# A change to a kernel

A Trainium2 kernel in Tile. Each change is traced through the code before it is run; then its result is given, and at the end why.

## The inputs

From the reference program:

~~~python
D_MODEL = 2048
BATCH = 1
SEQ = 512
DEPTH = 1
MEM_LEN = 256
MIX_W = D_MODEL
LRU_W = MIX_W // 4
LRU_BLOCKS = 4
LRU_CONV = 4
LRU_C = 8.0
ML_W = 3 * MIX_W // 8
ML_HEADS = 4
ML_DH = ML_W // ML_HEADS
ML_QKV_BLOCK = 4
ML_CONV = 4
ML_CHUNK = 128
MO_W = MIX_W - LRU_W - ML_W
MO_HEADS = 6
MO_DH = MO_W // MO_HEADS
MOBA_BLOCK = 256
MOBA_TOPK = 3
MOBA_Q_CHUNK = 16
XA_HEADS = 4
XA_DH = 128
XA_W = XA_HEADS * XA_DH
RMS_EPS = 1e-6
LN_EPS = 1e-5
NEG_INF = -1e30
SPLIT_SIZES = (LRU_W, LRU_W, ML_W, ML_W, ML_W, ML_HEADS, ML_HEADS, MO_W, MO_W, MO_W, MO_W)
IN_COLS = sum(SPLIT_SIZES)
SPLIT_POINTS = tuple(int(v) for v in np.cumsum(SPLIT_SIZES)[:-1])
N_MEM = 256
EPS = 1e-6
NEG = -1e30
POOL_WINDOWS = (2, 4, 8, 16)
POOL_GROUPS = 4
POOL_GW = D_MODEL // 8
POOL_W = POOL_GROUPS * POOL_GW
SWA_CONFIGS = ((128, 1), (512, 4), (2048, 16))
SWA_GROUPS = 3
SWA_HPG = 4
SWA_HEADS = SWA_GROUPS * SWA_HPG
HEAD_DIM = 128
SWA_QKV = SWA_HEADS * HEAD_DIM
BLK = 128
GLA_HEADS = 4
def setup_inputs(seed=0):
    out = dict(first_inputs(seed))
    for name, value in second_inputs(seed + 1).items():
        if name != "x":
            out[name + "_2"] = value
    return out
def setup_inputs(seed=0):
    import zlib
    import numpy as np
    out = dict(_drawn_inputs(seed))
    spreads = {}
    factors = {'lru_ba': 8.0,
     'lru_bx': 8.0,
     'ml_conv_b': 3.846,
     'ml_bi': 8.0,
     'ml_norm_g': 5.972,
     'xa_norm_g': 8.0,
     'mem_norm_g': 8.0,
     'g_mem_2': 8.0,
     'pool_scale_2': 21.849,
     'w_alpha_2': 4.757,
     'b_alpha_2': 8.0,
     'g_gla_2': 8.0,
     'w_br_swa_2': 3.183}
    for name, (base, spread) in spreads.items():
        noise = np.random.default_rng([zlib.crc32(name.encode()), seed]).standard_normal(out[name].shape)
        drawn = base * np.exp(spread * noise) if base else spread * noise
        out[name] = jnp.asarray(drawn.astype(out[name].dtype))
    for name, factor in factors.items():
        out[name] = (out[name] * factor).astype(out[name].dtype)
    return out
~~~

## The kernel

This version passes the check below. Parts that the changes do not touch are left out, as marked.

~~~python
from contextlib import ExitStack
import concourse.bass as bass
import concourse.tile as tile
from concourse import mybir
from concourse.masks import make_identity
from concourse._compat import with_exitstack
F32 = mybir.dt.float32
F32R = mybir.dt.float32r
I32 = mybir.dt.int32
AF = mybir.ActivationFunctionType
ALU = mybir.AluOpType
AX = mybir.AxisListType
P = 128
T = 512
D = 2048
KD = 16
BIG = 1e30
ML_H = 4
ML_DH = 192
MO_H = 6
SWA_HPG = 4
MO_SLOPES = [2.0 ** (-2.0 * (i + 1)) for i in range(4)] + [2.0 ** (-1.0), 2.0 ** (-3.0)]
SWA_SLOPES = [2.0 ** (-8.0 * (i + 1) / 12.0) for i in range(12)]
ISQ128 = 128.0 ** -0.5
PAR = {}
# ... lines 26 to 32 left out
NPAR = _n
@with_exitstack
def kernel_body(ctx: ExitStack, tc: tile.TileContext, I: dict, out: bass.AP, dbg=None):
    nc = tc.nc
    dbg = dbg or {}
    cst = ctx.enter_context(tc.tile_pool(name="cst", bufs=1))
    wp = ctx.enter_context(tc.tile_pool(name="wp", bufs=2))
    hs = ctx.enter_context(tc.tile_pool(name="hs", bufs=1))
    io = ctx.enter_context(tc.tile_pool(name="io", bufs=2))
    dr = ctx.enter_context(tc.tile_pool(name="dr", bufs=1, space=bass.MemoryType.DRAM))
    lin = ctx.enter_context(tc.tile_pool(name="lin", bufs=3, space=bass.MemoryType.PSUM))
    mx = ctx.enter_context(tc.tile_pool(name="mx", bufs=3, space=bass.MemoryType.PSUM))
    tp = ctx.enter_context(tc.tile_pool(name="tp", bufs=2, space=bass.MemoryType.PSUM))
    LD = nc.sync
    ST = nc.sync
    def mxp():
        return mx.tile([P, T], F32, tag="mx", name="mx")
    def tpp():
        return tp.tile([P, T], F32, tag="tp", name="tp")
    ident = cst.tile([P, P], F32, name="ident")
    make_identity(nc, ident)
    ones = cst.tile([P, P], F32, name="ones")
    nc.vector.memset(ones, 1.0)
    par = cst.tile([P, NPAR], F32, name="par")
    LD.dma_start(par, I["cpar"])
    def pc(name, j=0, n=1):
        o = PAR[name][0] + j
        return par[:, o:o + n]
    hpar = cst.tile([P, 96], F32, name="hpar")
    HPO = {}
# ... lines 63 to 68 left out
    gg = cst.tile([P, KD], F32, name="gg")
    nc.vector.tensor_tensor(gg, pc("fin_g", 0, KD), pc("pre_g", 0, KD), op=ALU.mult)
    def hc(name, j):
        return hpar[:, HPO[name] + j:HPO[name] + j + 1]
    dm = cst.tile([P, T], F32, name="dm")
    nc.gpsimd.iota(dm, pattern=[[1, T]], base=-384, channel_multiplier=-1, allow_small_or_imprecise_dtypes=True)
    dw = cst.tile([P, 256], F32, name="dw")
# ... lines 76 to 79 left out
    d32 = cst.tile([P, P], F32, name="d32")
# ... lines 81 to 84 left out
    def reset_mask(pool, tag, parts, chunk, bufs=1):
        t = pool.tile([P, T], F32, tag=tag, name=f"r{chunk}", bufs=bufs)[:parts]
        nc.gpsimd.memset(t, 1.0)
        nc.gpsimd.memset(t.rearrange("p (a b) -> p a b", b=chunk)[:, :, 0:1], 0.0)
        return t
    def split_tiles():
        return (wp.tile([P, 1024], F32R, tag="whi", name="whi", bufs=2),
                wp.tile([P, 1024], F32R, tag="wlo", name="wlo", bufs=2))
    def split_w(src, n):
        hi, lo = split_tiles()
        split_to(hi[:, :n], lo[:, :n], src)
        return hi, lo
    def load_w(src):
        raw = wp.tile([P, 2048], F32, tag="raw", name="raw", bufs=3)
        LD.dma_start(raw[:, :src.shape[1]], src)
        return raw
    def split_to(hi, lo, src):
        nc.scalar.copy(hi, src)
        nc.vector.tensor_tensor(lo, src, hi.bitcast(F32), op=ALU.subtract)
    class Plain:
        def __init__(self, tiles, per=4):
            self.t, self.per = tiles, per
        def hi(self, kt):
            return self.t[kt // self.per][:, 0, kt % self.per]
        def lo(self, kt):
            return self.t[kt // self.per][:, 1, kt % self.per]
    def slot(i, shape, dt=F32, name="sl"):
        return hs.tile(shape, dt, tag=f"s{i}", name=f"{name}{i}")
    def plain(slots):
        return Plain([slot(i, [P, 2, 4, T], F32R, "h") if isinstance(i, int) else i for i in slots])
    def mm3(ps, whi, wlo, H, kt, first, last):
        nc.tensor.matmul(ps, whi, H.hi(kt), start=first, stop=False)
        nc.tensor.matmul(ps, whi, H.lo(kt), start=False, stop=False)
        nc.tensor.matmul(ps, wlo, H.hi(kt), start=False, stop=last)
    def linp():
        return lin.tile([P, T], F32, tag="lin", name="lin")
    def proj_T(units, nk, H, evac):
        ct = 0
        ps = None
        for u in units:
            raw = load_w(u)
            for hf in range(2):
                whi, wlo = split_w(raw[:, hf * 1024:(hf + 1) * 1024], 1024)
                for b in range(8):
                    kt = (hf * 8 + b) % nk
                    if kt == 0:
                        ps = linp()
                    s = slice(b * P, (b + 1) * P)
                    mm3(ps, whi[:, s], wlo[:, s], H, kt, kt == 0, kt == nk - 1)
                    if kt == nk - 1:
                        evac(ct, ps)
                        ct += 1
    def proj_K(units, H, k0, nk, evac):
        for ct in range(units.shape[0]):
# ... lines 139 to 141 left out
            while i < nk:
                n = min(nk - i, (nk + 1) // 2 if nk > 8 else nk)
                whi, wlo = split_w(raw[:, i * P:(i + n) * P], n * P)
                for b in range(n):
                    s = slice(b * P, (b + 1) * P)
                    mm3(ps, whi[:, s], wlo[:, s], H, k0 + i + b, i + b == 0, i + b == nk - 1)
                i += n
            evac(ct, ps)
    SM = ("M2", "M4", "M3", "M5", "M1", "M7", "M6")
    HSRC = {"M2": ("c", "d", ALU.add), "M4": ("d",), "M5": ("a", "b", ALU.add), "M3": ("a",),
            "M1": ("a", "d", ALU.add), "M7": ("b", "d", ALU.subtract), "M6": ("c", "a", ALU.subtract)}
    WSRC = {"M2": ("11",), "M4": ("21", "11", ALU.subtract), "M5": ("22",), "M3": ("12", "22", ALU.subtract),
            "M1": ("11", "22", ALU.add), "M7": ("21", "22", ALU.add), "M6": ("11", "12", ALU.add)}
    MDST = {"M1": (("11", 1.0), ("22", 1.0)), "M2": (("21", 1.0), ("22", -1.0)), "M3": (("12", 1.0), ("22", 1.0)),
            "M4": (("11", 1.0), ("21", 1.0)), "M5": (("11", -1.0), ("12", 1.0)), "M6": (("22", 1.0),), "M7": (("11", 1.0),)}
    class Combos:
        def __init__(self):
            self.t = {m: slot(i, [P, 2, 8, 256], F32R, "c") for i, m in enumerate(SM)}
        def fill(self, xs, m, buf):
            src = HSRC[m]
            for kg in range(2):
                h1, h2 = xs[kg], xs[kg + 2]
                part = {"a": h1[:, :, :256], "c": h1[:, :, 256:], "b": h2[:, :, :256], "d": h2[:, :, 256:]}
                ks = slice(4 * kg, 4 * kg + 4)
                hi, lo = self.t[m][:, 0, ks], self.t[m][:, 1, ks]
                if len(src) == 1:
                    v = part[src[0]]
                else:
                    v = buf(m, kg)
                    eng = nc.gpsimd if m in ("M1", "M7") and kg else nc.vector
                    eng.tensor_tensor(v, part[src[0]], part[src[1]], op=src[2])
                split_to(hi, lo, v)
        def put(self, k, h1, h2, buf):
            part = {"a": h1[:, :256], "c": h1[:, 256:], "b": h2[:, :256], "d": h2[:, 256:]}
            jobs = []
            for m in SM:
                src = HSRC[m]
                hi, lo = self.t[m][:, 0, k], self.t[m][:, 1, k]
                v = part[src[0]]
                if len(src) > 1:
                    v = buf()
                    nc.gpsimd.tensor_tensor(v, part[src[0]], part[src[1]], op=src[2])
                jobs.append((hi, lo, v))
            return jobs
        @staticmethod
        def scale(xs, g, rb):
            for j in range(4):
                for kg in (0, 2, 1, 3):
                    x, gc = xs[kg][:, j], g(4 * kg + j)
                    if j < 2:
                        nc.vector.scalar_tensor_tensor(x, x, gc, rb, op0=ALU.mult, op1=ALU.mult)
                    else:
                        nc.scalar.activation(x, x, AF.Copy, scale=gc)
                        eng = nc.gpsimd if kg else nc.vector
                        eng.tensor_tensor(x, x, rb, op=ALU.mult)
    def proj_S(units, C, fns, lead=None):
        for pr in range(0, len(units), 2):
            r1, r2 = load_w(units[pr]), load_w(units[pr + 1])
            part = {"11": r1[:, :1024], "21": r1[:, 1024:], "12": r2[:, :1024], "22": r2[:, 1024:]}
            ct = [io.tile([P, T], F32, tag="ev", name="ev", bufs=4) for _ in range(2)]
            cc = {f"{t + 1}{j + 1}": fns[pr + j].half(ct[j], t) for j in range(2) for t in range(2)}
            seen = set()
            f1, f2 = fns[pr].src, fns[pr + 1].src
            for m in SM:
                if lead:
                    lead(m)
                src = WSRC[m]
                whi, wlo = split_tiles()
                if len(src) == 1:
                    v = part[src[0]]
                else:
                    v = wp.tile([P, 1024], F32, tag="ws", name="ws")
                    nc.gpsimd.tensor_tensor(v, part[src[0]], part[src[1]], op=src[2])
                split_to(whi, wlo, v)
                ps = linp()[:, :256]
                h = C.t[m]
                for k in range(8):
                    s = slice(k * P, (k + 1) * P)
                    nc.tensor.matmul(ps, whi[:, s], h[:, 0, k], start=(k == 0), stop=False)
                    nc.tensor.matmul(ps, whi[:, s], h[:, 1, k], start=False, stop=False)
                    nc.tensor.matmul(ps, wlo[:, s], h[:, 0, k], start=False, stop=(k == 7))
                p1, p2 = f1(ps), f2(ps)
                for o, sg in MDST[m]:
                    dst, p = cc[o], p1 if o in ("11", "21") else p2
                    if o not in seen:
                        seen.add(o)
                        nc.scalar.activation(dst, p, AF.Copy, scale=sg)
                    else:
                        nc.vector.tensor_tensor(dst, dst, p, op=ALU.add if sg > 0 else ALU.subtract)
            for j in range(2):
                fns[pr + j].finish(ct[j])
    def narrow(raw, n, C, scratch):
        def pack(src, nm):
            t = scratch(nm, [P, 8, 2 * n], F32R)
            split_to(t[:, :, :n], t[:, :, n:], src)
            return t
        w1, w2 = raw[:, 0:8], raw[:, 8:16]
        df = scratch(4, [P, 2, 8, n], F32)
        nc.vector.tensor_tensor(df[:, 0], w1, w2, op=ALU.subtract)
        nc.vector.tensor_tensor(df[:, 1], w2, w1, op=ALU.subtract)
        ps = linp()
        for t, terms in enumerate((((df[:, 0], "M3"), (w2, "M5")), ((w1, "M2"), (df[:, 1], "M4")))):
            i = 0
            for src, m in terms:
                pk = pack(src, 2 * t + i // 16)
                for k in range(8):
                    for q in range(2):
                        nc.tensor.matmul(ps[:2 * n, t * 256:(t + 1) * 256], pk[:, k], C.t[m][:, q, k],
                                         start=(i == 0), stop=(i == 31))
                        i += 1
        return ps[:2 * n]
    def sub(units, a, b):
        return [units[i] for i in range(a, b)]
    scr = {}
    def spill(name, src, view=None):
        d = dr.tile([src.shape[0], T], F32, tag=name, name=name)
        scr[name] = d
        ST.dma_start(d, src)
        if name in dbg:
            nc.gpsimd.dma_start(dbg[name], src)
    def ev_tile():
        return io.tile([P, T], F32, tag="ev", name="ev", bufs=4)
    flip = [0]
    def copy_any(dst, src):
        flip[0] ^= 1
        if flip[0]:
            nc.scalar.copy(dst, src)
        else:
            nc.vector.tensor_copy(dst, src)
    rr = None
    def rescale(t):
        if rr is not None:
            nc.vector.tensor_tensor(t, t, rr, op=ALU.mult)
    def rescale_perm(t, perm):
        if rr is not None:
            tv = t if perm is None else t.rearrange("p (c l) -> p c l", c=perm)
            rv = rr if perm is None else rr.rearrange("p (l c) -> p c l", c=perm)
            nc.vector.tensor_tensor(tv, tv, rv, op=ALU.mult)
    class Raw:
        def __init__(self, name, perm=None):
            self.name, self.perm = name, perm
        def half(self, t, i):
            if self.perm is None:
                return t[:, i * 256:(i + 1) * 256]
            n = 256 // self.perm
            return t.rearrange("p (c l) -> p c l", c=self.perm)[:, :, i * n:(i + 1) * n]
        def src(self, ps):
            return ps if self.perm is None else ps.rearrange("p (l c) -> p c l", c=self.perm)
        def finish(self, t):
            rescale_perm(t, self.perm)
            spill(self.name, t)
    class Silu2(Raw):
        def finish(self, t):
            rescale(t)
            th = io.tile([P, T], F32, tag="th", name="th")
            nc.scalar.activation(th, t, AF.Tanh, scale=0.5)
            nc.vector.scalar_tensor_tensor(t, th, 1.0, t, op0=ALU.add, op1=ALU.mult)
            spill(self.name, t)
    class Tanh(Raw):
        def __init__(self, name, bias):
            super().__init__(name)
            self.bias = bias
        def finish(self, t):
            rescale(t)
            nc.scalar.activation(t, t, AF.Tanh, scale=0.5, bias=self.bias)
            spill(self.name, t)
    def ld_stage(src, n=T):
        t = io.tile([P, T], F32, tag="st", name="st")
        LD.dma_start(t[:, :n], src)
        return t
    def ld_mix(src, parts=P):
        t = mp.tile([P, T], F32, tag="mst", name="mst", bufs=2)[:parts]
        LD.dma_start(t, src)
        return t
    def y_tile():
        return mp.tile([P, T], F32, tag="yo", name="yo", bufs=2)
    class Sq:
        def __init__(self, pool, n=T, tag="acc", bufs=2, eng=None):
            self.n, self.c, self.late = n, 0, None
            self.eng = [eng] if eng else [nc.vector, nc.gpsimd]
            self.a = [pool.tile([P, T], F32, tag=tag, name="acc", bufs=bufs)[:, :n] for _ in self.eng]
        def flush(self):
            if self.late:
                k, q = self.late
                self.eng[k].tensor_tensor(self.a[k], self.a[k], q, op=ALU.add)
                self.late = None
        def add(self, src, scale=1.0, eng=None, late=False):
            self.flush()
            k = self.c % len(self.eng)
            if self.c < len(self.eng):
                nc.scalar.activation(self.a[k], src, AF.Square, scale=scale)
            else:
                q = io.tile([P, T], F32, tag="th", name="sq")[:, :self.n]
                if eng:
                    eng.tensor_tensor(q, src, src, op=ALU.mult)
                else:
                    nc.scalar.activation(q, src, AF.Square, scale=scale)
                self.late = k, q
                if not late:
                    self.flush()
            self.c += 1
        def mean_sq(self, dst_ps, col):
            self.flush()
            m = len(self.a)
            for i in range(self.n // P):
                for k in range(m):
                    nc.tensor.matmul(dst_ps[:, col + i:col + i + 1], self.a[k][:, i * P:(i + 1) * P], ones[:, 0:1],
                                     start=(k == 0), stop=(k == m - 1))
    def rsqrt(r, x, t, n, scale, bias):
        nc.vector.tensor_scalar(t, x, scale, bias, op0=ALU.mult, op1=ALU.add)
        nc.scalar.activation(r, t, AF.Sqrt)
        nc.vector.reciprocal(r, r)
        nc.vector.scalar_tensor_tensor(t, t, -0.5, r, op0=ALU.mult, op1=ALU.mult)
        nc.vector.tensor_tensor(t, t, r, op=ALU.mult)
        nc.vector.scalar_tensor_tensor(r, t, 1.5, r, op0=ALU.add, op1=ALU.mult)
    def rstd_of(ms_ps, col, nt):
        r = io.tile([P, 8], F32, tag="rst", name="rst", bufs=4)
        rsqrt(r[:, 4:4 + nt], ms_ps[:, col:col + nt], r[:, :nt], nt, 1.0 / D, 1e-6)
        return r[:, 4:4 + nt]
    def bcast_cols(cols, nt, pool, tag, bufs=1):
        pb = mxp()
        for i in range(nt):
            dg = io.tile([P, P], F32, tag="dg", name="dg", bufs=2)
            nc.vector.tensor_scalar_mul(dg, ident, cols[:, i:i + 1])
            nc.tensor.matmul(pb[:, i * P:(i + 1) * P], ones, dg, start=True, stop=True)
        rb = pool.tile([P, nt * P], F32, tag=tag, name="rb", bufs=bufs)
        nc.scalar.copy(rb, pb[:, :nt * P])
        return rb
    def load_H(H, names):
        for kt, nm in enumerate(names):
            s = ld_stage(scr[nm])
            split_to(H.hi(kt), H.lo(kt), s)
    class MemKV:
        def __init__(self, src, g, wk_units, wv_units, pre):
            self.src, self.g, self.units, self.pre = src, g, (wk_units, wv_units), pre
            self.d = [dr.tile([P, 1024], F32, tag=f"{pre}{k}", name=f"{pre}{k}") for k in range(2)]
        def unit(self, kind, u, pv, buf):
            if kind == 0 and u == 0:
                self.sq = Sq(io, 256, "ev", 4)
# ... lines 381 to 403 left out
        def finish(self, kind, pv):
            if kind == 0:
                ms = tpp()
                self.sq.mean_sq(ms, 0)
                self.rs = cst.tile([P, 2], F32, tag="mrs", name="mrs")
                nc.vector.tensor_copy(self.rs, rstd_of(ms, 0, 2))
            d = self.d[kind]
            for r in range(2):
                t = io.tile([P, T], F32, tag="th", name="kvt")
                nc.scalar.activation(t, pv[r], AF.Copy, scale=self.rs[:, r:r + 1])
                if kind == 0:
                    pt = tpp()
                    for h in range(4):
                        nc.tensor.transpose(pt[:, h * P:(h + 1) * P], t[:, h * P:(h + 1) * P], ident)
                    nc.scalar.copy(t, pt)
                    ST.dma_start(d.rearrange("p (h b) -> p h b", h=4)[:, :, r * P:(r + 1) * P], t.rearrange("p (h b) -> p h b", h=4))
                else:
                    ST.dma_start(d[:, r * T:(r + 1) * T], t)
        def part(self, kind, buf, ps=linp):
            pv = [ps() for _ in range(2)]
            for u in range(4):
                self.unit(kind, u, pv, buf)
            self.finish(kind, pv)
    def ld_kv(pool, kv):
        kT = pool.tile([P, 4, 256], F32, tag="x4a", name="akT")
        LD.dma_start(kT.rearrange("p a b -> p (a b)"), kv[0])
        vN = [ld_stage(kv[1][:, r * T:(r + 1) * T]) for r in range(2)]
        return kT, vN
    S0 = ExitStack()
    kp_ = S0.enter_context(tc.tile_pool(name="kp0", bufs=1))
    xs = [kp_.tile([P, 4, T], F32, name=f"xc{i}") for i in range(2)]
    xl = slot(6, [P, 8, T], name="xl")
    xs += [xl[:, 0:4], xl[:, 4:8]]
    cs = slot(5, [P, 4, 4, 256], name="cs")
    def cs_buf(m, kg):
        if m in ("M7", "M6"):
            return kp_.tile([P, 4, 256], F32, tag="cs", name="cs")
        return cs[:, (2 if m == "M5" else 0) + kg]
    sq = Sq(io, T, "ev", 4)
    for i in range(8):
        j = 2 * (i % 2)
        LD.dma_start(xs[i // 2][:, j:j + 2], I["xT"][:, 2 * i:2 * i + 2])
        for k in range(2):
            sq.add(xs[i // 2][:, j + k], eng=nc.vector if i % 2 and k else None)
    ms = tpp()
    sq.mean_sq(ms, 0)
    rb = bcast_cols(rstd_of(ms, 0, 4), 4, io, "ev", 4)
    C = Combos()
    C.scale(xs, lambda kt: pc("mix_g", kt), rb)
    mkv = MemKV(I["memT"], "mem_g", I["xa_wk"], I["xa_wv"], "xkv")
    mkv.part(0, lambda i, dt: kp_.tile([P, T], dt, tag="kv", name="kv"))
    wl1 = I["w_in"]
    proj_S(sub(wl1, 0, 2), C, [Raw("mo_q0"), Raw("mo_k0")], lambda m: C.fill(xs, m, cs_buf))
    S0.close()
    PA = ExitStack()
    mp = PA.enter_context(tc.tile_pool(name="mp", bufs=1))
    def log1p_exp_neg_abs(u, a, z):
        nc.vector.scalar_tensor_tensor(a, z, -1.0, z, op0=ALU.mult, op1=ALU.max)
        nc.scalar.activation(a, a, AF.Exp, scale=-1.0)
        nc.vector.tensor_scalar_add(u, a, 1.0)
        nc.vector.scalar_tensor_tensor(a, u, -1.0, a, op0=ALU.add, op1=ALU.subtract)
        nc.scalar.activation(u, u, AF.Ln)
        nc.vector.tensor_tensor(u, u, a, op=ALU.subtract)
    XW = T + 3
    def mtile(tag, shape=None, name=None, bufs=1):
        return mp.tile(shape or [P, XW], F32, tag=tag, name=name or tag, bufs=bufs)
    def mlstm_gates():
        row = lambda tag: mtile(tag)[0:4, :T]
        ig, z, lf, b, e, tmp = (row(t) for t in ("oq", "ok", "ovN", "opT", "osc0", "osc1"))
        M = cst.tile([P, T], F32, tag="rr", name="mM")[0:4]
        gb = mp.tile([4, 2], F32, name="gb")
        LD.dma_start(gb, I["ml_b"])
        for j, (t, o) in enumerate(((ig, 0), (z, 4))):
            lo = ld_mix(scr["ml_if"][8 + o:12 + o], 4)
            LD.dma_start(t, scr["ml_if"][o:o + 4])
            nc.vector.scalar_tensor_tensor(t, t, gb[:, j:j + 1], lo, op0=ALU.add, op1=ALU.add)
# ... lines 480 to 485 left out
        mprev = mp.tile([4, 8], F32, name="mprev")
# ... lines 487 to 498 left out
        nc.scalar.activation(emm, emm, AF.Exp, scale=-1.0)
        ct = tpp()
# ... lines 501 to 506 left out
        col = mp.tile([P, 4, 4, 4], F32, name="mcol")
        colf = col.rearrange("p c q h -> p (c q h)")
        nc.vector.tensor_copy(colf[:, 0:60], ct[:, 0:60])
        wk = mp.tile([P, 3, 4], F32, name="mwk")
        nc.vector.tensor_scalar_mul(wk, col[:, 0:3, 3, :], float(ML_DH) ** -0.5)
        so = tpp()
        sd = mp.tile([4, 3, 4], F32, name="msd")
# ... lines 514 to 516 left out
        sold = mp.tile([P, 3, 4], F32, name="msold")
        nc.vector.tensor_copy(sold.rearrange("p c h -> p (c h)"), so[:, 0:12])
        return dict(col=col, wk=wk, sold=sold, M=M)
    def to_N(src, dst):
        pt = tpp()
        for c in range(4):
            nc.tensor.transpose(pt[:, c * P:(c + 1) * P], src[:, c * P:(c + 1) * P], ident)
        nc.scalar.copy(dst, pt)
        return dst.rearrange("p (a b) -> p a b", a=4)
    def moba_head(h):
# ... lines 527 to 531 left out
        for i in range(4):
# ... lines 533 to 537 left out
            m = mp.tile([P, 4], F32, tag="om", name="om", bufs=2)
# ... lines 539 to 554 left out
    for h in range(MO_H):
# ... lines 556 to 560 left out
        else:
            graw = mtile("ok", [P, KD, 8])
            LD.dma_start(graw, I["w_if"])
            gps = narrow(graw, 8, C, lambda i, sh, dt: mp.tile(sh, dt, tag=("osc0", "osc1", "opT", "ovN", "oq")[i], name="nw"))
# ... lines 565 to 567 left out
            G = mlstm_gates()
    proj_S(sub(wl1, 24, 32), C, [Raw(f"lru_x{j}") for j in range(4)] + [Silu2(f"lru_z{j}") for j in range(4)])
    moba_head(MO_H - 1)
    lc = mp.tile([P, 3, 4], F32, name="lc")
# ... lines 572 to 577 left out
        wa, wx = mtile("bdm", [P, P]), mtile("cmask", [P, P])
# ... lines 579 to 592 left out
        nc.scalar.activation(tr, pr, AF.Tanh, scale=0.5, bias=hc("lru_ba", g))
        nc.scalar.activation(ti, pi, AF.Tanh, scale=0.5, bias=hc("lru_bx", g))
        nc.scalar.activation(a, tr, AF.Exp, scale=lc[:, 0, g:g + 1], bias=lc[:, 0, g:g + 1])
        nc.scalar.activation(tr, tr, AF.Tanh, scale=lc[:, 1, g:g + 1], bias=lc[:, 1, g:g + 1])
# ... lines 597 to 601 left out
        nc.scalar.activation(r, r, AF.Exp, scale=-0.5)
# ... lines 603 to 618 left out
    bdm = mtile("bdm", [P, P])
# ... lines 620 to 625 left out
    bw = mp.tile([P, 3, 6, 4], F32, name="bw")
    LD.dma_start(bw, I["ml_qkv"])
    cmask = mtile("cmask", [P, P])
    nc.gpsimd.memset(cmask, 0.0)
    nc.gpsimd.affine_select(cmask, cmask, pattern=[[1, P]], compare_op=ALU.is_ge, fill=BIG, base=0, channel_multiplier=-1)
    def mlstm_pair(p, G):
        col, wk, sold, M = G["col"], G["wk"], G["sold"], G["M"]
        X = slot(4, [P, 4096], name="mX")
        Y = slot(5, [P, 4096], name="mY")
        Z = slot(6, [P, 4096], name="mZ")
# ... lines 636 to 699 left out
        for hh in range(2):
# ... lines 701 to 703 left out
            sel = mp.tile([4, P], F32, tag="msel", name="msel")
# ... lines 705 to 766 left out
    H = plain([0, 1, 2, 3])
    def take(names, k0):
        for i, nm in enumerate(names):
            t = ld_stage(scr[nm])
            split_to(H.hi(k0 + i), H.lo(k0 + i), t)
    take([f"y_lru{j}" for j in range(4)] + [f"y_mo{j}" for j in range(6)], 0)
    def ev_x1a(ct, ps):
        s = ld_stage(I["xT"][:, ct])
        t = ev_tile()
        nc.vector.tensor_tensor(t, ps, s, op=ALU.add)
        spill(f"x1a_{ct}", t)
    proj_K(I["w_out_a"], H, 0, 10, ev_x1a)
    mkv.part(1, lambda i, dt: mp.tile([P, T], dt, tag=("oq", "ok", "ovN", "opT")[i], name="kv"))
# ... lines 780 to 782 left out
    PB = ExitStack()
    xp = PB.enter_context(tc.tile_pool(name="xp", bufs=1))
    HX = plain([0, 1, 4, 5])
    sq = Sq(xp)
    def ev_x1(ct, ps):
        s = ld_stage(scr[f"x1a_{ct}"])
        t = ev_tile()
        nc.vector.tensor_tensor(t, ps, s, op=ALU.add)
        sq.add(t)
        g = pc("xa_g", ct)
        nc.scalar.activation(HX.hi(ct), t, AF.Copy, scale=g)
        nc.vector.scalar_tensor_tensor(HX.lo(ct), t, g, HX.hi(ct).bitcast(F32), op0=ALU.mult, op1=ALU.subtract)
        spill(f"x1_{ct}", t)
# ... lines 796 to 798 left out
    rx = cst.tile([P, 4], F32, name="rx")
    nc.vector.tensor_copy(rx, rstd_of(ms, 0, 4))
    rb = bcast_cols(rx, 4, xp, "rb")
# ... lines 802 to 809 left out
    HO = plain([xp.tile([P, 2, 4, T], F32R, name="ho")])
    def att_mem_head(q, kT, vN, h, pT, e, done):
        po = mxp()
        for i2 in range(2):
            sp = mxp()
            for a in range(2):
                i = 2 * i2 + a
                nc.tensor.matmul(sp[:, a * 256:(a + 1) * 256], q[:, i * P:(i + 1) * P], kT, start=True, stop=True)
            spv = sp.rearrange("p (a s) -> p a s", a=2)
            m = io.tile([P, 4, 2], F32, tag="am", name="am")
            nc.vector.reduce_max(m[:, 0], spv, axis=AX.X)
            nc.vector.tensor_scalar_mul(m[:, 1], m[:, 0], -ISQ128)
            ee = e[i2].rearrange("p (a s) -> p a s", a=2)
            for a in range(2):
                nc.scalar.activation(ee[:, a], spv[:, a], AF.Exp, scale=ISQ128, bias=m[:, 1, a:a + 1], accum_out=m[:, 2, a:a + 1])
            nc.vector.reciprocal(m[:, 3], m[:, 2])
            for a in range(2):
                nc.vector.tensor_scalar_mul(ee[:, a], ee[:, a], m[:, 3, a:a + 1])
            pt = tpp()
            for s in range(2):
                for a in range(2):
                    nc.tensor.transpose(pt[:, (2 * s + a) * P:(2 * s + a + 1) * P], ee[:, a, s * P:(s + 1) * P], ident)
            for s in range(2):
                copy_any(pT[s][:, i2 * 256:(i2 + 1) * 256], pt[:, s * 256:(s + 1) * 256])
        for s in range(2):
            nc.tensor.matmul(po, vN[s][:, h * P:(h + 1) * P], pT[s], start=(s == 0), stop=(s == 1))
        done(h, po)
# ... lines 837 to 846 left out
    s1 = Sq(xp, T, "acc", 2, nc.vector)
    s2 = Sq(xp, T, "acc", 2, nc.gpsimd)
    C = Combos()
    pair, jobs = [None], []
    sums, nsum = wp.tile([P, 2048], F32, tag="raw", name="hsum", bufs=3), [0]
    def sum_buf():
        nsum[0] = (nsum[0] + 1) % 8
        return sums[:, nsum[0] * 256:(nsum[0] + 1) * 256]
    def ev_x2(i, ps):
        ct = i // 2 + 8 * (i % 2)
# ... lines 857 to 860 left out
        nc.vector.tensor_tensor(t, ps, s, op=ALU.add)
        s1.add(t, late=True)
        s2.add(t, scale=pc("fin_g", ct), late=True)
        spill(f"x2_{ct}", t)
        if i % 2 == 0:
            pair[0] = wp.tile([P, 1024], F32, tag="ws", name="hn")
# ... lines 867 to 880 left out
    m2 = io.tile([P, 8], F32, tag="rst", name="rst2", bufs=4)
# ... lines 882 to 884 left out
    r12 = io.tile([P, 8], F32, tag="rst", name="r12", bufs=4)
# ... lines 886 to 892 left out
    PE_ = ExitStack()
    mp = PE_.enter_context(tc.tile_pool(name="mp2", bufs=1))
    wl2 = I["w_in_2"]
    u0 = 0
    def seg_proj(fns):
        nonlocal u0
        proj_S(sub(wl2, u0, u0 + len(fns)), C, fns)
        u0 += len(fns)
    def m2t(name="m2"):
        return mp.tile([P, T], F32, tag="m2", name=name, bufs=4)
    rcw = mp.tile([P, 16], F32, name="rcw")
    nc.gpsimd.iota(rcw, pattern=[[1, 16]], base=1, channel_multiplier=0, allow_small_or_imprecise_dtypes=True)
    nc.vector.reciprocal(rcw, rcw)
    def pool_group(g):
        w = 2 << g
        wpl = mp.tile([P, 2, 256], F32, tag="x4b", name="pw")
        LD.dma_start(wpl, I["w_pool"][:, g])
        pl = mp.tile([P, 2, T], F32, tag="x4a", name="pp")
        for j in range(2):
            x = m2t("px")
            LD.dma_start(x, scr[f"pa{2 * g + j}"])
            cur = x
            for lv in range(g + 1):
                sh = 1 << lv
                nx = m2t("ps")
                nc.vector.tensor_copy(nx[:, 0:sh], cur[:, 0:sh])
                nc.vector.tensor_tensor(nx[:, sh:], cur[:, sh:], cur[:, :T - sh], op=ALU.add)
                cur = nx
            nc.vector.scalar_tensor_tensor(pl[:, j], cur, 1.0 / w, x, op0=ALU.mult, op1=ALU.subtract)
            nc.vector.tensor_tensor(cur[:, 0:w], cur[:, 0:w], rcw[:, 0:w], op=ALU.mult)
            nc.vector.tensor_tensor(pl[:, j, 0:w], cur[:, 0:w], x[:, 0:w], op=ALU.subtract)
        for d in range(2):
            ps = mxp()
            for j in range(2):
                nc.tensor.matmul(ps, wpl[:, j, d * P:(d + 1) * P], pl[:, j], start=(j == 0), stop=(j == 1))
            z = ld_mix(scr[f"pg{2 * g + d}"])
            y = y_tile()
            nc.vector.scalar_tensor_tensor(y, ps, hc("pool_s", 2 * g + d), z, op0=ALU.mult, op1=ALU.mult)
            spill(f"y_a{2 * g + d}", y)
    lraw = mp.tile([P, KD, 16], F32, tag="x4a", name="lraw")
    LD.dma_start(lraw, I["w_lr"])
    lps = narrow(lraw, 16, C, lambda i, sh, dt: mp.tile(sh, dt, tag="m2", name="nw", bufs=4))
# ... lines 935 to 937 left out
    for g in range(4):
        f = [Raw(f"pa{2 * g}"), Raw(f"pa{2 * g + 1}"), Silu2(f"pg{2 * g}"), Silu2(f"pg{2 * g + 1}")]
        seg_proj(f)
    seg_proj([Raw(f"mq{j}") for j in range(4)] + [Silu2(f"mz{j}") for j in range(4)])
    nkT, nvN = ld_kv(mp, nkv)
    def mem_done(h, po):
        z = ld_mix(scr[f"mz{h}"])
        y = y_tile()
        nc.vector.scalar_tensor_tensor(y, po, 0.5, z, op0=ALU.mult, op1=ALU.mult)
        spill(f"y_m{h}", y)
# ... lines 948 to 952 left out
    PERM = {0: None, 1: 4, 2: 16}
    for hh in range(4):
        seg_proj([Raw(f"s{n}{g}{hh}", PERM[g]) for g in range(3) for n in ("q", "k", "v")] + [Silu2(f"sz{hh}")])
        pool_group(hh)
    for h in range(4):
        seg_proj([Raw(f"cq{h}"), Raw(f"ck{h}"), Raw(f"cv{2 * h}"), Raw(f"cv{2 * h + 1}"),
                  Silu2(f"cg{2 * h}"), Silu2(f"cg{2 * h + 1}")])
    for i in range(4):
        seg_proj([Tanh(f"g{i}_{d}", hc("b_merge", 16 * i + d)) for d in range(16)])
    def unperm(g, ap):
        return ap if g == 0 else ap.rearrange("p (l c) -> p c l", c=PERM[g])
    def asperm(g, ap):
        return ap if g == 0 else ap.rearrange("p (c l) -> p c l", c=PERM[g])
    ss = mp.tile([P, 3, 3, 4, 4], F32, name="ss")
    swt = [slot(i, [P, 4096], name="sw") for i in range(2)]
    def p_slice(hh, g, b):
        t = swt[hh // 2][:, 2048 * (hh % 2):]
        if g == 0:
            o = 0 if b == 0 else 128 + 256 * (b - 1)
            return t[:, o:o + (128 if b == 0 else 256)]
        o = 896 + 512 * (g - 1) + 128 * b
        return t[:, o:o + 128]
    def swa_scores(hh):
        for g in range(3):
# ... lines 977 to 999 left out
            nm = io.tile([P, 8], F32, tag="rst", name="wnm", bufs=4)[:, 0:4]
# ... lines 1001 to 1004 left out
    for hh in range(4):
        swa_scores(hh)
    def swa_merge():
# ... lines 1008 to 1010 left out
        la = mp.tile([4, 2, T], F32, tag="x4a", name="wla")
# ... lines 1012 to 1036 left out
    def swa_out(hh):
        acc = m2t("wacc")
        for g in range(3):
            vN = to_N(ld_mix(scr[f"sv{g}{hh}"]), m2t("wvN"))
            po = mxp()
            for b in range(4):
# ... lines 1043 to 1048 left out
                pT = mp.tile([P, 256], F32, tag="x4b" if b % 2 else "x4a", name="wpT")
# ... lines 1050 to 1062 left out
    for hh in range(4):
# ... lines 1064 to 1074 left out
    wl_ = mp.tile([32, 2, T], F32, tag="x4a", name="wal")
# ... lines 1076 to 1078 left out
    def gla_head(h):
        A = slot(0, [P, 8, T], name="gA")
        B = slot(1, [P, 8, T], name="gB")
# ... lines 1082 to 1097 left out
        nc.scalar.activation(z, bc, AF.Exp, scale=1.0 / 16)
# ... lines 1099 to 1101 left out
        nc.scalar.activation(kt_, bc, AF.Exp, scale=-1.0 / 16)
# ... lines 1103 to 1125 left out
        S = {0: None}
# ... lines 1127 to 1167 left out
    for i, (nm, nk, w, gi, sl) in enumerate((("y_a", 8, "w_br_pool", 0, (4, 5)), ("y_m", 4, "w_br_mem", 3, (6,)),
                                             ("y_b", 4, "w_br_swa", 1, (4,)), ("y_c", 8, "w_br_gla", 2, (5, 6)))):
        yh = plain(sl)
        load_H(yh, [f"{nm}{j}" for j in range(nk)])
        def ev_branch(ct, ps, i=i, gi=gi):
            g = ld_stage(scr[f"g{gi}_{ct}"])
            if i == 0:
                nc.vector.scalar_tensor_tensor(mg(ct), g, 1.0, ps, op0=ALU.add, op1=ALU.mult)
            else:
                t = ev_tile()
                nc.vector.scalar_tensor_tensor(t, g, 1.0, ps, op0=ALU.add, op1=ALU.mult)
                nc.gpsimd.tensor_tensor(mg(ct), mg(ct), t, op=ALU.add)
        proj_T(sub(I[w], 0, nk), nk, yh, ev_branch)
    FP = ExitStack()
    fp = FP.enter_context(tc.tile_pool(name="fp", bufs=1))
    H = plain([4, 0, 5, 6])
    for kt in range(KD):
        nc.scalar.activation(H.hi(kt), mg(kt), AF.Copy, scale=0.5)
        nc.vector.scalar_tensor_tensor(H.lo(kt), mg(kt), 0.5, H.hi(kt).bitcast(F32), op0=ALU.mult, op1=ALU.subtract)
    xmt = [slot(i, [P, 8, T], name="xm") for i in (2, 3)]
    rb1 = ld_stage(scr["rb1"])
    oft = [slot(1, [P, 8, T], name="of"), fp.tile([P, 8, T], F32, name="of2")]
    of = lambda kt: oft[kt // 8][:, kt % 8]
    sq = Sq(fp, T, "acc", 1, nc.vector)
    def ev_o(ct, ps):
        sq.add(ps)
        nc.vector.tensor_scalar_mul(of(ct), ps, pc("post_g", ct))
        t = xmt[ct // 8][:, ct % 8]
        LD.dma_start(t, scr[f"x2_{ct}"])
        nc.vector.scalar_tensor_tensor(t, t, pc("fin_g", ct), rb1, op0=ALU.mult, op1=ALU.mult)
# ... lines 1198 to 1200 left out
    rb = bcast_cols(rstd_of(ms, 0, 4), 4, fp, "rb")
    for kt in range(KD):
        eng = nc.gpsimd if kt % 3 == 2 else nc.vector
        o = of(kt)
        eng.tensor_tensor(o, o, rb, op=ALU.mult)
# ... lines 1206 to 1208 left out
def _layout(inputs):
# ... lines 1210 to 1212 left out
    def blocks(m):
        k, c = m.shape
        nk = k // 128
        cpu = 16 // nk
        u = c // (128 * cpu)
        return np.ascontiguousarray(m.reshape(nk, 128, u, cpu, 128).transpose(2, 1, 3, 0, 4)).reshape(u, 128, 2048)
    def rows_n(m):
        return np.ascontiguousarray(m.reshape(4, 4, 128, 512).transpose(0, 2, 1, 3)).reshape(4, 128, 2048)
    def actT(x):
        n = x.shape[0]
        return np.ascontiguousarray(x.T.reshape(16, 128, n).transpose(1, 0, 2))
    def mlp(off=0):
        s = []
        for p in range(2):
            for h in (2 * p, 2 * p + 1):
                s.append(slice(off + h * 192, off + h * 192 + 128))
            for h in (2 * p, 2 * p + 1):
                s.append(slice(off + h * 192 + 128, off + h * 192 + 192))
        return s
    def ml_order(v):
        return np.concatenate([v[..., s] for s in mlp()], axis=-1)
    o = {}
    o["xT"], o["memT"], o["mem2T"] = actT(a["x"][0]), actT(a["mem"][0]), actT(a["mem_2"][0])
    W = w["w_in"]
    cols = []
    for h in range(6):
        for b in (3336, 4104, 4872, 5640):
            cols.append(W[:, b + h * 128:b + (h + 1) * 128])
    cols.append(W[:, 0:1024])
    cols += [W[:, s] for s in mlp(1024)] + [W[:, s] for s in mlp(1792)] + [W[:, s] for s in mlp(2560)]
    o["w_in"] = blocks(np.concatenate(cols, axis=1))
    o["w_if"] = np.ascontiguousarray(W[:, 3328:3336].reshape(16, 128, 8).transpose(1, 0, 2))
    Wo = w["w_out"]
    tiles = lambda m: np.ascontiguousarray(
        m.reshape(-1, 128, 16, 128).transpose(2, 1, 0, 3)).reshape(16, 128, -1)
    o["w_out_a"] = tiles(np.concatenate([Wo[0:512], Wo[1280:2048]], axis=0))
# ... lines 1249 to 1252 left out
    W = w["w_in_2"]
    off = np.cumsum([0, 1024, 1024, 1536, 1536, 1536, 512, 512, 512, 1024, 1024, 16, 512, 512, 8192]).tolist()
    t = lambda b, j: W[:, off[b] + j * 128:off[b] + (j + 1) * 128]
    cols = []
    for g in range(4):
        cols += [t(0, 2 * g), t(0, 2 * g + 1), t(1, 2 * g), t(1, 2 * g + 1)]
    cols += [t(11, j) for j in range(4)] + [t(12, j) for j in range(4)]
    for hh in range(4):
        for g in range(3):
            cols += [t(2, 4 * g + hh), t(3, 4 * g + hh), t(4, 4 * g + hh)]
        cols.append(t(5, hh))
    for h in range(4):
        cols += [t(6, h), t(7, h), t(8, 2 * h), t(8, 2 * h + 1), t(9, 2 * h), t(9, 2 * h + 1)]
    cols.append(W[:, off[13]:])
    o["w_in_2"] = blocks(np.concatenate(cols, axis=1))
    o["w_lr"] = np.ascontiguousarray(W[:, off[10]:off[11]].reshape(16, 128, 16).transpose(1, 0, 2))
    o["mem_wk"], o["mem_wv"] = rows_n(w["w_mem_kv_2"][:, :512]), rows_n(w["w_mem_kv_2"][:, 512:])
    for n in ("pool", "swa", "gla", "mem"):
        o["w_br_" + n] = blocks(w[f"w_br_{n}_2"])
    o["w_out_2"] = blocks(w["w_out_2"])
    col = lambda v: v.reshape(-1, 128).T
    taps = lambda m: m.reshape(4, -1, 128).transpose(2, 1, 0).reshape(128, -1)
    pars = dict(mix_g=col(w["mix_norm_g"]), lru_cw=taps(w["lru_conv_w"]), lru_cb=col(w["lru_conv_b"]),
                lru_ba=col(w["lru_ba"]), lru_bx=col(w["lru_bx"]), lru_lam=col(w["lru_lambda"]),
                ml_cw=taps(ml_order(w["ml_conv_w"])), ml_cb=col(ml_order(w["ml_conv_b"])),
# ... lines 1278 to 1293 left out
def kernel(**inputs):
    import numpy as np
    import concourse.bacc as bacc
    from concourse.bass_utils import run_bass_kernel_spmd
    arrays = {f"in_{k}": v for k, v in _layout(inputs).items()}
    nc = bacc.Bacc("TRN2", target_bir_lowering=False, num_devices=1)
    I = {k[3:]: nc.dram_tensor(k, v.shape, mybir.dt.from_np(v.dtype), kind="ExternalInput").ap() for k, v in arrays.items()}
    out = nc.dram_tensor("out_0_dram", (D, T), F32, kind="ExternalOutput").ap()
    with tile.TileContext(nc) as tc:
        kernel_body(tc, I, out)
    r = run_bass_kernel_spmd(nc, [arrays], core_ids=[0])
    return np.ascontiguousarray(np.asarray(r.results[0]["out_0_dram"]).T)[None]
~~~

## The check

Each version is built for the chip and then run in the instruction-level simulator with its race detector on. The run must end, and the outputs must be finite and agree with the reference within bounds. A version can fail by a data race, a semaphore race, a deadlock, NaN or inf, wrong values, a read of memory that it has not written, or a refusal by the build. The simulator fills memory that was never written with NaN and refuses most reads of bytes that still belong to an earlier tile. Tile gives a tile its slot at its first write; tiles of one tag take their slots in the order in which the code first writes them, while other ready work may be reordered; a deadlock over slots is found when the kernel is built.

## Change 1, to the kernel above

~~~diff
--- before.py
+++ after.py
@@ -147,72 +147,60 @@
                     mm3(ps, whi[:, s], wlo[:, s], H, k0 + i + b, i + b == 0, i + b == nk - 1)
                 i += n
             evac(ct, ps)
-    SM = ("M2", "M4", "M3", "M5", "M1", "M7", "M6")
-    HSRC = {"M2": ("c", "d", ALU.add), "M4": ("d",), "M5": ("a", "b", ALU.add), "M3": ("a",),
-            "M1": ("a", "d", ALU.add), "M7": ("b", "d", ALU.subtract), "M6": ("c", "a", ALU.subtract)}
-    WSRC = {"M2": ("11",), "M4": ("21", "11", ALU.subtract), "M5": ("22",), "M3": ("12", "22", ALU.subtract),
-            "M1": ("11", "22", ALU.add), "M7": ("21", "22", ALU.add), "M6": ("11", "12", ALU.add)}
-    MDST = {"M1": (("11", 1.0), ("22", 1.0)), "M2": (("21", 1.0), ("22", -1.0)), "M3": (("12", 1.0), ("22", 1.0)),
-            "M4": (("11", 1.0), ("21", 1.0)), "M5": (("11", -1.0), ("12", 1.0)), "M6": (("22", 1.0),), "M7": (("11", 1.0),)}
+    SM = ("a", "b", "s2", "s1", "s4", "s3", "d")
+    HSRC = {"s1": ("c", "d", ALU.add), "s2": ("s1", "a", ALU.subtract), "s3": ("a", "c", ALU.subtract),
+            "s4": ("b", "s2", ALU.subtract)}
+    WSRC = {"a": "11", "b": "21", "s2": "t2", "s3": "t3", "s1": "t1", "s4": "22", "d": "t4"}
+    WSUM = {"t1": ("12", "11"), "t2": ("22", "t1"), "t3": ("22", "12"), "t4": ("21", "t2")}
+    MDST = {"a": (("11", None), ("21", None)), "b": (("11", "11"),), "s2": (("21", "21"),), "s1": (("22", "21"),),
+            "s4": (("12", "22"),), "s3": (("21", "21"), ("22", "22")), "d": (("21", "21"),)}
     class Combos:
         def __init__(self):
             self.t = {m: slot(i, [P, 2, 8, 256], F32R, "c") for i, m in enumerate(SM)}
-        def fill(self, xs, m, buf):
-            src = HSRC[m]
+        def fill(self, part, m):
+            for v in ("s1", "s2") if m == "s2" else (m,):
+                if v in HSRC and (v, m) != ("s1", "s1"):
+                    x, y, op = HSRC[v]
+                    for kg in range(2):
+                        eng = nc.gpsimd if kg else nc.vector
+                        eng.tensor_tensor(part[v][kg], part[x][kg], part[y][kg], op=op)
             for kg in range(2):
-                h1, h2 = xs[kg], xs[kg + 2]
-                part = {"a": h1[:, :, :256], "c": h1[:, :, 256:], "b": h2[:, :, :256], "d": h2[:, :, 256:]}
                 ks = slice(4 * kg, 4 * kg + 4)
-                hi, lo = self.t[m][:, 0, ks], self.t[m][:, 1, ks]
-                if len(src) == 1:
-                    v = part[src[0]]
-                else:
-                    v = buf(m, kg)
-                    eng = nc.gpsimd if m in ("M1", "M7") and kg else nc.vector
-                    eng.tensor_tensor(v, part[src[0]], part[src[1]], op=src[2])
-                split_to(hi, lo, v)
+                split_to(self.t[m][:, 0, ks], self.t[m][:, 1, ks], part[m][kg])
         def put(self, k, h1, h2, buf):
             part = {"a": h1[:, :256], "c": h1[:, 256:], "b": h2[:, :256], "d": h2[:, 256:]}
-            jobs = []
-            for m in SM:
-                src = HSRC[m]
-                hi, lo = self.t[m][:, 0, k], self.t[m][:, 1, k]
-                v = part[src[0]]
-                if len(src) > 1:
-                    v = buf()
-                    nc.gpsimd.tensor_tensor(v, part[src[0]], part[src[1]], op=src[2])
-                jobs.append((hi, lo, v))
-            return jobs
+            for m, (x, y, op) in HSRC.items():
+                part[m] = buf()
+                nc.gpsimd.tensor_tensor(part[m], part[x], part[y], op=op)
+            return [(self.t[m][:, 0, k], self.t[m][:, 1, k], part[m]) for m in SM]
         @staticmethod
-        def scale(xs, g, rb):
-            for j in range(4):
-                for kg in (0, 2, 1, 3):
+        def scale(xs, g, rb, kgs):
+            for kg in kgs:
+                for j in range(4):
                     x, gc = xs[kg][:, j], g(4 * kg + j)
-                    if j < 2:
+                    if j % 2:
                         nc.vector.scalar_tensor_tensor(x, x, gc, rb, op0=ALU.mult, op1=ALU.mult)
                     else:
                         nc.scalar.activation(x, x, AF.Copy, scale=gc)
-                        eng = nc.gpsimd if kg else nc.vector
+                        eng = nc.gpsimd if j else nc.vector
                         eng.tensor_tensor(x, x, rb, op=ALU.mult)
     def proj_S(units, C, fns, lead=None):
         for pr in range(0, len(units), 2):
             r1, r2 = load_w(units[pr]), load_w(units[pr + 1])
             part = {"11": r1[:, :1024], "21": r1[:, 1024:], "12": r2[:, :1024], "22": r2[:, 1024:]}
-            ct = [io.tile([P, T], F32, tag="ev", name="ev", bufs=4) for _ in range(2)]
+            ct = [ev_tile() for _ in range(2)]
             cc = {f"{t + 1}{j + 1}": fns[pr + j].half(ct[j], t) for j in range(2) for t in range(2)}
-            seen = set()
             f1, f2 = fns[pr].src, fns[pr + 1].src
             for m in SM:
                 if lead:
                     lead(m)
-                src = WSRC[m]
-                whi, wlo = split_tiles()
-                if len(src) == 1:
-                    v = part[src[0]]
-                else:
-                    v = wp.tile([P, 1024], F32, tag="ws", name="ws")
-                    nc.gpsimd.tensor_tensor(v, part[src[0]], part[src[1]], op=src[2])
-                split_to(whi, wlo, v)
+                v = WSRC[m]
+                for nm in ("t1", "t2") if m == "s2" else (v,):
+                    if nm in WSUM and nm not in part:
+                        x, y = WSUM[nm]
+                        part[nm] = part[y] if nm == "t4" else wp.tile([P, 1024], F32, tag="ws", name="ws")
+                        nc.gpsimd.tensor_tensor(part[nm], part[x], part[y], op=ALU.subtract)
+                whi, wlo = split_w(part[v], 1024)
                 ps = linp()[:, :256]
                 h = C.t[m]
                 for k in range(8):
@@ -220,30 +208,27 @@
                     nc.tensor.matmul(ps, whi[:, s], h[:, 0, k], start=(k == 0), stop=False)
                     nc.tensor.matmul(ps, whi[:, s], h[:, 1, k], start=False, stop=False)
                     nc.tensor.matmul(ps, wlo[:, s], h[:, 0, k], start=False, stop=(k == 7))
-                p1, p2 = f1(ps), f2(ps)
-                for o, sg in MDST[m]:
-                    dst, p = cc[o], p1 if o in ("11", "21") else p2
-                    if o not in seen:
-                        seen.add(o)
-                        nc.scalar.activation(dst, p, AF.Copy, scale=sg)
+                for o, x in MDST[m]:
+                    p = f1(ps) if o in ("11", "21") else f2(ps)
+                    if x is None:
+                        nc.scalar.copy(cc[o], p)
                     else:
-                        nc.vector.tensor_tensor(dst, dst, p, op=ALU.add if sg > 0 else ALU.subtract)
+                        nc.vector.tensor_tensor(cc[o], cc[x], p, op=ALU.add)
             for j in range(2):
                 fns[pr + j].finish(ct[j])
     def narrow(raw, n, C, scratch):
-        def pack(src, nm):
-            t = scratch(nm, [P, 8, 2 * n], F32R)
+        def pack(src, i):
+            t = scratch(i, [P, 8, 2 * n], F32R)
             split_to(t[:, :, :n], t[:, :, n:], src)
             return t
         w1, w2 = raw[:, 0:8], raw[:, 8:16]
-        df = scratch(4, [P, 2, 8, n], F32)
-        nc.vector.tensor_tensor(df[:, 0], w1, w2, op=ALU.subtract)
-        nc.vector.tensor_tensor(df[:, 1], w2, w1, op=ALU.subtract)
+        df = scratch(3, [P, 8, n], F32)
+        nc.vector.tensor_tensor(df, w2, w1, op=ALU.subtract)
+        p1, p2, p3 = pack(w1, 0), pack(w2, 1), pack(df, 2)
         ps = linp()
-        for t, terms in enumerate((((df[:, 0], "M3"), (w2, "M5")), ((w1, "M2"), (df[:, 1], "M4")))):
+        for t, terms in enumerate((((p1, "a"), (p2, "b")), ((p1, "s1"), (p3, "d")))):
             i = 0
-            for src, m in terms:
-                pk = pack(src, 2 * t + i // 16)
+            for pk, m in terms:
                 for k in range(8):
                     for q in range(2):
                         nc.tensor.matmul(ps[:2 * n, t * 256:(t + 1) * 256], pk[:, k], C.t[m][:, q, k],
@@ -435,10 +420,9 @@
     xl = slot(6, [P, 8, T], name="xl")
     xs += [xl[:, 0:4], xl[:, 4:8]]
     cs = slot(5, [P, 4, 4, 256], name="cs")
-    def cs_buf(m, kg):
-        if m in ("M7", "M6"):
-            return kp_.tile([P, 4, 256], F32, tag="cs", name="cs")
-        return cs[:, (2 if m == "M5" else 0) + kg]
+    halves = lambda c, t: [xs[c + i][:, :, t * 256:(t + 1) * 256] for i in range(2)]
+    part = {"a": halves(0, 0), "c": halves(0, 1), "b": halves(2, 0), "d": halves(2, 1), "s1": [cs[:, 0], cs[:, 1]],
+            "s2": [cs[:, 2], cs[:, 3]], "s3": halves(0, 0), "s4": [cs[:, 2], cs[:, 3]]}
     sq = Sq(io, T, "ev", 4)
     for i in range(8):
         j = 2 * (i % 2)
@@ -449,11 +433,19 @@
     sq.mean_sq(ms, 0)
     rb = bcast_cols(rstd_of(ms, 0, 4), 4, io, "ev", 4)
     C = Combos()
-    C.scale(xs, lambda kt: pc("mix_g", kt), rb)
+    def lead(m):
+        if m in ("a", "b"):
+            C.scale(xs, lambda kt: pc("mix_g", kt), rb, (0, 1) if m == "a" else (2, 3))
+        if m == "d":
+            for i in range(2):
+                dc = xs[i][:, :, 256:]
+                (nc.gpsimd.tensor_copy if i else nc.scalar.copy)(dc, part["d"][i])
+            part["d"] = halves(0, 1)
+        C.fill(part, m)
     mkv = MemKV(I["memT"], "mem_g", I["xa_wk"], I["xa_wv"], "xkv")
     mkv.part(0, lambda i, dt: kp_.tile([P, T], dt, tag="kv", name="kv"))
     wl1 = I["w_in"]
-    proj_S(sub(wl1, 0, 2), C, [Raw("mo_q0"), Raw("mo_k0")], lambda m: C.fill(xs, m, cs_buf))
+    proj_S(sub(wl1, 0, 2), C, [Raw("mo_q0"), Raw("mo_k0")], lead)
     S0.close()
     PA = ExitStack()
     mp = PA.enter_context(tc.tile_pool(name="mp", bufs=1))
@@ -951,8 +943,15 @@
         e = [m2t("ae") for _ in range(2)]
         att_mem_head(q, nkT[:, h], nvN, h, pT, e, mem_done)
     PERM = {0: None, 1: 4, 2: 16}
+    swa_fns = []
+    for hp in range(2):
+        hh2 = (2 * hp, 2 * hp + 1)
+        swa_fns += [Raw(f"s{n}0{hh}") for hh in hh2 for n in ("q", "k")] + [Raw(f"sv0{hh}") for hh in hh2]
+        swa_fns += [Silu2(f"sz{hh}") for hh in hh2]
+        for g in range(1, 3):
+            swa_fns += [Raw(f"s{n}{g}{hh}", PERM[g]) for hh in hh2 for n in ("q", "k")] + [Raw(f"sv{g}{hh}", PERM[g]) for hh in hh2]
     for hh in range(4):
-        seg_proj([Raw(f"s{n}{g}{hh}", PERM[g]) for g in range(3) for n in ("q", "k", "v")] + [Silu2(f"sz{hh}")])
+        seg_proj(swa_fns[10 * hh:10 * hh + 10])
         pool_group(hh)
     for h in range(4):
         seg_proj([Raw(f"cq{h}"), Raw(f"ck{h}"), Raw(f"cv{2 * h}"), Raw(f"cv{2 * h + 1}"),
@@ -1257,10 +1256,12 @@
     for g in range(4):
         cols += [t(0, 2 * g), t(0, 2 * g + 1), t(1, 2 * g), t(1, 2 * g + 1)]
     cols += [t(11, j) for j in range(4)] + [t(12, j) for j in range(4)]
-    for hh in range(4):
+    for hp in range(2):
+        hh2 = (2 * hp, 2 * hp + 1)
         for g in range(3):
-            cols += [t(2, 4 * g + hh), t(3, 4 * g + hh), t(4, 4 * g + hh)]
-        cols.append(t(5, hh))
+            cols += [t(b, 4 * g + hh) for hh in hh2 for b in (2, 3)] + [t(4, 4 * g + hh) for hh in hh2]
+            if g == 0:
+                cols += [t(5, hh) for hh in hh2]
     for h in range(4):
         cols += [t(6, h), t(7, h), t(8, 2 * h), t(8, 2 * h + 1), t(9, 2 * h), t(9, 2 * h + 1)]
     cols.append(W[:, off[13]:])
~~~

### Trace

1. Hunks in order.
 - `SM`, `HSRC`, `WSRC`, `WSUM`, `MDST`: new seven-product scheme. Slot tags s0..s6 now hold a, b, s2, s1, s4, s3, d.
 - `fill`, `put`, `scale`: operand sums by name. `put` takes four ring buffers where five were taken, and `scale` takes `kgs`.
 - `proj_S`: t1..t4 in tag "ws" (2 bufs), and `cc[o] = cc[x] + p`.
 - `narrow`: three packs and one `df`.
 - First phase: `part` map over `xs` and `cs`, and a `lead` that scales, copies d and fills.
 - `swa_fns` and the `w_in_2` column order.

2. Is the algebra right? `part` in `proj_S` puts k-half 1 and 2 of column tile 1 in "11" and "21", and of tile 2 in "12" and "22". H is a, c (k-half 1, time halves 1, 2) and b, d (k-half 2). With key time-then-tile, the targets are 11 = W11a+W21b, 12 = W12a+W22b, 21 = W11c+W21d, 22 = W12c+W22d.
 - s1=c+d, s2=c+d-a, s3=a-c, s4=b-s2.
 - t1=12-11, t2=22-12+11, t3=22-12, t4=21-t2.
 - After "a": 11 = 21 = W11a. After "b": 11 is complete.
 - After "s2": 21 = W11a + t2·s2 =: U2.
 - "s1": 22 = U2 + t1·s1. "s4": 12 = 22 + W22·s4.
 - "s3": 21 = U2 + t3·s3, and 22 gains t3·s3. "d": 21 gains t4·d.

3. Expand each result.
 - U2: t2·s2 = (W22-W12+W11)(c+d-a).
 - Adding t1·s1 = (W12-W11)(c+d) gives W11a + W22(c+d) - (W22-W12+W11)a = W22(c+d) + (W12-W22)a.
 - 12: adding W22(b-c-d+a) leaves W12a + W22b. Correct.
 - 22: adding (W22-W12)(a-c) leaves W22d + W12c. Correct.
 - 21: U2 + (W22-W12)(a-c) is W11a + (W22-W12)d + W11(c+d-a), which is W11c + (W22-W12+W11)d. Adding (W21-t2)d gives W11c + W21d. Correct.
 - The sign of t4 is reversed from the textbook and the final op is ADD, so they match.

4. Does `cc["22"] = cc["21"] + f2(ps)` mix layouts? The halves belong to different `fns`, so a pair with unequal `perm` would fail. `swa_fns` for hp=0 is q00,k00,q01,k01,sv00,sv01,sz0,sz1, then q,k,q,k,v,v with PERM[1], then six with PERM[2]: 20 entries. The slices [0:10] and [10:20] cut at an even place, after q10,k10. Every pair has one perm. For perm 4 the views are [P,4,64] on both sides. The other printed calls use Raw, Silu2 and Tanh without perm. The moba calls inside lines 527 to 560 are left out, and `Raw("mo_q0")` shows no perm there.

5. Do the columns follow? For hp, g: `t(2),t(3)` for both heads, then two `t(4)`; after g=0 two `t(5)`. That is q,k,q,k,v,v,sz,sz,q,k,q,k,v,v,..., the order of `swa_fns`. Total 40, and `u0` advances 4×10. The `scr` names are unchanged, and every spill is traced before `swa_scores`.

6. "ws" slots, by hand. At "s2" t1 takes slot A and t2 takes B. t2 reads t1; t1 is split at "s1" (already in `part`, no recompute). At "s3" t3 needs a slot: A is free after the split of t1. At "d", `part["t4"] = part["t2"]`, so B is overwritten with 21 - t2. The split of t2 at "s2" came earlier, and Tile orders this WAR. The output equals in1 address for address, so each element is read before its own write. The next pair's t1 waits only for earlier readers. No cycle.

7. `fill` in the first phase, trip by trip.
 - "a": `scale` on kg 0,1, then split xs[0..1][:,:,:256] to s0.
 - "b": `scale` on kg 2,3, then split to s1.
 - "s2": s1 = c+d into cs[0],cs[1]; s2 = s1-a into cs[2],cs[3]; all four quarters are already scaled.
 - "s1": the test `(v, m) != ("s1", "s1")` skips the compute; split to s3.
 - "s4": b - s2 in place over cs[2..3], after s2's split; to s4.
 - "s3": a - c in place over a; a's later readers are none.
 - "d": c is dead after s3, so d is copied there and split.

8. Are slots 5 and 6 free in time? `C.t["s3"]` shares tag s5 with `cs`, and `cs` is last read in the split of s4, one step earlier. `C.t["d"]` shares s6 with `xl`. b was last read at s4, and d at the copies, after which `part["d"] = halves(0, 1)` names xs[0..1]. So the split reads the kp0 tiles while writing s6. Without that copy it would wait on itself; with it, it closes.

9. `rb` now lives longer, in io tag "ev" with 4 bufs. First writes: two Sq accumulators, `rb`, two of `MemKV`'s Sq, then `ct[0]` at "a". The first pair is released by `mean_sq`. At "a" the live set is at most `rb`, two MemKV tiles and `ct[0]`: four. `ct[1]` is first written at "s1", past the last use of `rb` in the "b" scale. So no slot cycle there. The body of `unit` is partly left out, but its printed Sq is the one counted.

10. `narrow`: t=0 is w1·a + w2·b. t=1 is w1(c+d) + (w2-w1)d = w1c + w2d. `i` runs 0..31 per t over 2 terms × 16, so start and stop fall right. The two column groups share a bank but run one after the other, and the Trainium skill's PSUM page says clearing `has_written` leaves data intact, so the first group's finished sums stay. Second call: df, p1, p2, p3 are four "m2" tiles for four bufs. First call: 512-byte packs, distinct tags, within `scratch` indices 0..3.

11. `put`: s1, s2, s3, s4 in dict order, so s2 finds s1 and s4 finds s2. Four of the eight ring buffers are used per call, so reuse comes after two calls; formerly five. Seven jobs remain, each (hi, lo, v). The job for d is now last and reads the "hn" tile. When jobs are drained lies in `ev_x2`, lines 867 to 880, left out, so the last reader's time is not visible.

12. Legality. The sums on Pool read SBUF only (`part`, `r1`, `r2`, "ws"). `nc.vector.tensor_tensor(cc[o], cc[x], p)` has one PSUM input, within the Trainium skill's limit of one for VectorE (PSUM page). The F32R operands are still written by `split_to`. `ev_tile` is defined after `proj_S` but before its first call. Is precision lost? t2 and s2 sum three blocks each, and s4 and t4 four, against two before: a small growth on split fp32.

13. Weighing. The algebra, the layouts and the slot lives all close. The riskiest access is the write of `C.t["d"]` over `xl`, closed by `part["d"] = halves(0, 1)` after the copy. Remaining doubt: the unseen job drain and slightly larger rounding. The forecast is that the version should pass.

Verdict before the run: it passes the check (chance of passing: 87 in 100).

### Result

The version passed the check.

## Why change 1 passed

A near version deadlocked:

~~~text
DeadlockException: Deadlock detected!
Tile ws_633 (needed by I-634, InstTensorTensor from kernel.py::202) is waiting for a slot of tag 'ws' (without tag= or offset=, a tile's tag is its name) of pool 'wp' (bufs=2); all of that tag's slots are held by ws_593, ws_595.
Tile mX4_7233 (needed by I-7237, InstMemset from kernel.py::645) is waiting for a slot of tag 's4' of pool 'hs' (bufs=1); all of that tag's slots are held by c4_209.
Tile mZ6_7235 (needed by I-7236, InstMemset from kernel.py::644) is waiting for a slot of tag 's6' of pool 'hs' (bufs=1); all of that tag's slots are held by c6_211.
[cut]
~~~

From that version to this one:

~~~diff
--- before.py
+++ after.py
@@ -148,11 +148,11 @@
                 i += n
             evac(ct, ps)
-    SM = ("a", "b", "s2", "s3", "s1", "s4", "d")
+    SM = ("a", "b", "s2", "s1", "s4", "s3", "d")
     HSRC = {"s1": ("c", "d", ALU.add), "s2": ("s1", "a", ALU.subtract), "s3": ("a", "c", ALU.subtract),
             "s4": ("b", "s2", ALU.subtract)}
     WSRC = {"a": "11", "b": "21", "s2": "t2", "s3": "t3", "s1": "t1", "s4": "22", "d": "t4"}
     WSUM = {"t1": ("12", "11"), "t2": ("22", "t1"), "t3": ("22", "12"), "t4": ("21", "t2")}
-    MDST = {"a": (("11", None), ("12", None)), "b": (("11", "11"),), "s2": (("12", "12"),), "s3": (("21", "12"),),
-            "s1": (("22", "21"), ("12", "12")), "s4": (("12", "12"),), "d": (("21", "21"),)}
+    MDST = {"a": (("11", None), ("21", None)), "b": (("11", "11"),), "s2": (("21", "21"),), "s1": (("22", "21"),),
+            "s4": (("12", "22"),), "s3": (("21", "21"), ("22", "22")), "d": (("21", "21"),)}
     class Combos:
         def __init__(self):
@@ -423,5 +423,5 @@
     halves = lambda c, t: [xs[c + i][:, :, t * 256:(t + 1) * 256] for i in range(2)]
     part = {"a": halves(0, 0), "c": halves(0, 1), "b": halves(2, 0), "d": halves(2, 1), "s1": [cs[:, 0], cs[:, 1]],
-            "s2": [cs[:, 2], cs[:, 3]], "s3": halves(0, 0), "s4": halves(0, 0)}
+            "s2": [cs[:, 2], cs[:, 3]], "s3": halves(0, 0), "s4": [cs[:, 2], cs[:, 3]]}
     sq = Sq(io, T, "ev", 4)
     for i in range(8):
~~~

The place where it could most easily break is the order in `SM` against the two slots of tag "ws". At "s2" `proj_S` writes t1 and t2, which fill both slots. t2 must live until "d", where `part["t4"] = part[y]` reuses its tile. So t3 can be written only once t1 has been split at "s1". `SM = ("a", "b", "s2", "s1", "s4", "s3", "d")` puts that split before "s3".

The near version had "s3" before "s1". Its message says that `ws_633`, needed by an `InstTensorTensor`, waits while `ws_593` and `ws_595` hold all of the tag's slots. These are likely t3, t1 and t2. t1 is released only by its split at "s1", and that split writes a later `whi` tile. Tiles of one tag are first written in code order, so that `whi` waits behind the "s3" `whi`, which needs t3: a cycle. The other lines of the message are likely its consequences: `c4_209` and `c6_211` still hold tags s4 and s6.

The deciding rule is Tile's slot rule, as stated for the check, and the message shows it at work. The new `MDST` fits the new order: "s1" forms `cc["22"]` from `cc["21"]` before "s3" adds to both.

On a chip. No chip run of this version is shown, and a pass in the simulator leaves that open.

The trace in hindsight. The forecast was right. Step 6 decided it: t1 and t2 fill both slots, and "A is free after the split of t1". That order of "s1" and "s3" is the one the near version lacked. Step 6 does not say why a wrong order could not be repaired by the scheduler, which is the first-write order of `whi`. Step 13 calls the write over `xl` the riskiest; the run shows nothing against that write.



Steps 4, 9 and 11 met left-out lines: the moba calls, `unit` and the job drain of `ev_x2`. The pass settles, for the simulator, the drain of step 11 and the rounding doubt of step 12.

To carry over. When a change reorders products that share a tag with as many slots as long-lived tiles, list for each new tile which earlier one has had its last reader in the new order, and check that this reader does not itself need a tile that is first written behind the waiting one.
